# A change to a kernel

A Trainium2 kernel in raw Bass. Each change is traced through the code before it is run; then its result is given, and at the end why.

## The inputs

From the reference program:

~~~python
D_MODEL = 1024
BATCH = 1
SEQ = 512
DEPTH = 1
DEC_BATCH = 8
DEC_SEQ = 1
PAST_LEN = 4096
PAGE_SIZE = 128
N_META = 16
RWKV_WIDTH = D_MODEL // 2
RWKV_HEAD_DIM = 64
RWKV_HEADS = RWKV_WIDTH // RWKV_HEAD_DIM
DECAY_LORA = 64
AAA_LORA = 64
GATE_LORA = 128
SHIFT_WIDTH = 3 * RWKV_WIDTH + DECAY_LORA + AAA_LORA + GATE_LORA
LNX_EPS = 64e-5
RET_WIDTH = D_MODEL // 2
RET_HEADS = 4
RET_KEY_DIM = RET_WIDTH // RET_HEADS
RET_VAL_DIM = RET_WIDTH // RET_HEADS
RET_CHUNK = 128
ROPE_BASE = 10000.0
IN_WIDTH = SHIFT_WIDTH + 4 * RET_WIDTH + 2 * D_MODEL
N_GROUPS = 4
EXPERTS_PER_GROUP = 4
N_EXPERTS = N_GROUPS * EXPERTS_PER_GROUP
TOP_K = 2
EXPERT_FF = 256
RMS_EPS = 1e-6
kernel_name = "rwkv7_retention_hier_moe_step"
F32 = jnp.float32
_drawn_inputs = setup_inputs
def setup_inputs(seed: int = 0) -> dict:
    key = jax.random.key(seed)
    ks = jax.random.split(key, 40)
    n = lambda i, shape, s: jax.random.normal(ks[i], shape, F32) * s
    L = DEPTH
    return {
        'x_prompt': n(0, (BATCH, SEQ, D_MODEL), 1.0),
        'x_sample': n(1, (DEC_BATCH, DEC_SEQ, D_MODEL), 1.0),
        'state_wkv': n(2, (L, DEC_BATCH, RWKV_HEADS, RWKV_HEAD_DIM, RWKV_HEAD_DIM), 1.0),
        'state_shift': n(3, (L, DEC_BATCH, SHIFT_WIDTH), 1.0),
        'state_ret': n(4, (L, DEC_BATCH, RET_HEADS, RET_KEY_DIM, RET_VAL_DIM), 0.5),
        'meta_tokens': n(5, (N_META, D_MODEL), 1.0),
        'norm1_g': 1.0 + n(6, (L, D_MODEL), 0.05),
        'w_in': n(7, (L, D_MODEL, IN_WIDTH), D_MODEL ** -0.5),
        'shift_mu': jax.random.uniform(ks[8], (L, SHIFT_WIDTH), F32),
        'decay_w0': jax.random.uniform(ks[9], (L, RWKV_WIDTH), F32, -6.0, 1.0),
        'decay_up': n(10, (L, DECAY_LORA, RWKV_WIDTH), 0.1),
        'aaa_a0': n(11, (L, RWKV_WIDTH), 0.1),
        'aaa_up': n(12, (L, AAA_LORA, RWKV_WIDTH), 0.5 * AAA_LORA ** -0.5),
        'gate_up': n(13, (L, GATE_LORA, RWKV_WIDTH), GATE_LORA ** -0.5),
        'k_k': 0.85 + n(14, (L, RWKV_WIDTH), 0.05),
        'k_a': 1.0 + n(15, (L, RWKV_WIDTH), 0.05),
        'r_k': n(16, (L, RWKV_HEADS, RWKV_HEAD_DIM), 0.1),
        'lnx_w': 1.0 + n(17, (L, RWKV_WIDTH), 0.05),
        'lnx_b': n(18, (L, RWKV_WIDTH), 0.01),
        'w_branch_a': n(19, (L, RWKV_WIDTH, D_MODEL), RWKV_WIDTH ** -0.5),
        'w_branch_b': n(20, (L, RET_WIDTH, D_MODEL), RET_WIDTH ** -0.5),
        'w_out': n(21, (L, D_MODEL, D_MODEL), D_MODEL ** -0.5),
        'norm2_g': 1.0 + n(22, (L, D_MODEL), 0.05),
        'router_group_w': n(23, (L, D_MODEL, N_GROUPS), D_MODEL ** -0.5),
        'router_group_b': n(24, (L, N_GROUPS), 0.01),
        'router_expert_w': n(25, (L, D_MODEL, N_EXPERTS), D_MODEL ** -0.5),
        'router_expert_b': n(26, (L, N_EXPERTS), 0.01),
        'expert_w_gate': n(27, (L, N_EXPERTS, D_MODEL, EXPERT_FF), D_MODEL ** -0.5),
        'expert_w_up': n(28, (L, N_EXPERTS, D_MODEL, EXPERT_FF), D_MODEL ** -0.5),
        'expert_w_down': n(29, (L, N_EXPERTS, EXPERT_FF, D_MODEL), EXPERT_FF ** -0.5),
        'final_norm_g': 1.0 + n(30, (D_MODEL,), 0.05),
    }
def setup_inputs(seed=0):
    import zlib
    import numpy as np
    out = dict(_drawn_inputs(seed))
    spreads = {}
    factors = {'lnx_b': 5.41, 'router_group_b': 7.312, 'router_expert_b': 8.0}
    for name, (base, spread) in spreads.items():
        noise = np.random.default_rng([zlib.crc32(name.encode()), seed]).standard_normal(out[name].shape)
        drawn = base * np.exp(spread * noise) if base else spread * noise
        out[name] = jnp.asarray(drawn.astype(out[name].dtype))
    for name, factor in factors.items():
        out[name] = (out[name] * factor).astype(out[name].dtype)
    return out
~~~

## The kernel

This version passes the check below. Parts that the changes do not touch are left out, as marked.

~~~python
import math
from contextlib import ExitStack
import numpy as np
import concourse.bass as bass
from concourse import mybir
F32 = mybir.dt.float32
I32 = mybir.dt.int32
BF16 = mybir.dt.bfloat16
ALU = mybir.AluOpType
ACT = mybir.ActivationFunctionType
AX = mybir.AxisListType
P = 128
D = 1024
KD = D // P
META, SEQ, NB = 16, 512, 8
TP = META + SEQ
T = TP + NB
HT = T // 2
PAST = 4096
NP = 4
RH = 4
C = 64
CHUNKS = [(c * C, min(C, TP - c * C)) for c in range((TP + C - 1) // C)]
H = 32
LEVELS = [1, 2, 4, 8, 16]
DECAY = math.exp(-0.5)
EPS = 1e-6
LNX_EPS = 64e-5
NE, NG, EPG, FF = 16, 4, 4, 256
SLOTS = P
TT = (T + P - 1) // P
LASTT = T - (TT - 1) * P
CAP = 96
ROUNDS = (T + CAP - 1) // CAP
NPASS = NE * CAP // P
NWE = 6
UNUSED = 4096
LATE = 3
SHIFT_TILES = 14
RET0, GA0, GB0 = 14, 30, 38
def place_of(e):
    return NG * (e % EPG) + e // EPG
def expert_at(i):
    return EPG * (i % NG) + i // NG
VEC = {}
# ... lines 46 to 50 left out
NVEC = _n
CON = {}
# ... lines 53 to 60 left out
NCON = _n
NKEEP = CON["perm"][0]
NFIRST = CON["ones"][0]
def constants():
    t = np.zeros((P, NCON), np.float32)
    def put(name, a):
        o, w = CON[name]
        a = np.asarray(a, np.float32).reshape(a.shape[0], -1)
        t[:a.shape[0], o:o + w] = a
# ... lines 70 to 91 left out
    def half(b, r, c):
        return (r // (2 * b) == c // (2 * b)) & (r // b % 2 == 1) & (c // b % 2 == 0)
# ... lines 94 to 105 left out
    put("split", np.tile(np.stack(np.broadcast_arrays(p[:, None], np.arange(TT)[None] - UNUSED // P), 2), (1, 2, 1)))
# ... lines 107 to 109 left out
GAMMA = [float(1.0 - 2.0 ** (-5.0 - h)) for h in range(RH)]
RS = [0, 2 * P, TP]
RB = []
# ... lines 113 to 117 left out
NB_H = len(RB) // RH
PARTS = {"j_proj": 4, "j_bb": 2}
UNITS = [(p, p + 1, 0, HT) for p in range(NP)] + [(0, 2, HT, SEQ), (2, 4, HT, SEQ), (0, NP, SEQ, T)]
VAR = [(0, NP, 0, HT), (NP, NP + 2, HT, SEQ), (6, 7, SEQ, T)]
def order():
    def proj(m):
        return [("j_proj", m, 0), ("j_proj", m, 1)]
# ... lines 125 to 127 left out
    bigs += [(RET0 + 12 + h, hf) for h in range(RH) for hf in range(2)]
    behind = [[] for _ in range(len(bigs) + 1)]
    for h in range(RH):
        b = 6 * h + 6
# ... lines 132 to 141 left out
        for i, (j, hf) in zip((4, 4, 5, 5) if h == 0 else range(b - 5, b - 1), ropes):
            behind[i].append(("j_rope", j, hf))
    for h in range(RH - 1):
        behind[26 + 2 * h].append(("osq", h))
    s = [("sq", 0), ("sq", 1), ("j_norm", 0, 0), ("j_norm", 0, 1)]
    for i, (m, hf) in enumerate(bigs):
        s += [("j_proj", m, hf)] + behind[i]
    s += behind[len(bigs)]
    small = {}
    def put(n, hf, *steps):
        small.setdefault((n, hf), []).extend(steps)
    put(0, 0, ("osq", RH - 1), ("phase2",))
    for h in range(RH):
        put(h // 2, h % 2 if h < 2 else h % 2, ("j_orms", h, 0), ("j_orms", h, 1))
    for h, n in enumerate((1, 2, 3, 6)):
        put(n, 1, ("orn", h))
    put(3, 0, ("lora_in",))
    for p in range(NP):
        put((3, 4, 5, 7)[p], 0, ("kk_in", p))
        for hf in range(2):
            put((4, 5, 7, 8)[p], hf if p < 3 else 0, ("j_kkn", p, hf))
            put(8 + p, hf if p else 1, ("j_lora", "w", p, hf), ("j_lora", "a", p, hf))
            put(9 + p, hf, ("j_lora", "g", p, hf))
        put(9 + p, 1, ("scan", p))
        put(10 + p, 0, ("bon_in", p))
    for n, m in enumerate([12, 13, 4, 5, 6, 7, 0, 1, 2, 3, 8, 9, 10, 11]):
        for hf in range(2):
            s += [("j_proj", m, hf)] + small.get((n, hf), [])
    fill = []
    def parts(st, n):
        return [("pre", st, i) for i in range(n - 1)] + [st]
    for m in range(8):
        for st in proj(GB0 + m):
            fill += parts(st, PARTS["j_proj"])
        for hf in range(2):
            fill += parts(("j_bb", m, hf), PARTS["j_bb"])
    for m in range(8):
        for st in proj(GA0 + m):
            fill += parts(st, PARTS["j_proj"])
    side = []
    now, made = [0], [-9]
    def whole_job():
        return not fill or fill[0][0] == "pre" and fill[0][2] == 0
    def beside(n=1):
        out = []
        while side and n and not side[0][0].startswith("j_"):
            out.append(side.pop(0))
            made[0] = now[0]
            n -= 1
        return out
    def take(n, b=0):
        out = []
        for _ in range(n):
            if whole_job() and bonus and not (side and side[0][0].startswith("j_")):
                out += [bonus.pop(0), bonus.pop(0)]
            elif whole_job() and side and side[0][0].startswith("j_") and now[0] - made[0] >= 2:
                out.append(side.pop(0))
                if side and side[0][0] == "j_mean":
                    out.append(side.pop(0))
            elif b:
                out += beside()
                b -= 1
            if fill:
                out.append(fill.pop(0))
            now[0] += 1
        return out
    def prep(c, *what):
        return [(k, c, i) for k, i in what] if c < len(CHUNKS) else []
    def solved(c):
        if c < 0:
            return [], [], [], [], []
        w = CHUNKS[c][1]
        return ([("wk_r", c)], [("wk_sa", c)], [("wk_y", c)] if w > H else [], [("wk_sb", c)] if w > H else [],
                [("wk_s", c)])
# ... lines 216 to 219 left out
    def norms(g):
        n0, n1, _, _ = VAR[g]
        out = [("j_var", g)] + [("ln_r", g, i) for i in range(2 if g < 2 else 1)]
        for n in range(n0, n1):
            p0, p1, _, _ = UNITS[n]
            out += [("j_bc", n)] if g < 2 else [("ln_w", n, p0)]
            out += [("ln_b", n, p) for p in range(p0, p1 if g < 2 else 1)] + [("ln_g", n)]
        return out
    s += [("wk_e", 0)] + prep(0, ("wk_p", 0), ("wk_p", 1), ("wk_p", 2), ("wk_p", 3), ("wk_d", 0), ("wk_d", 1)) + take(6)
    for c in range(-1, len(CHUNKS) - 1):
        w = CHUNKS[c + 1][1]
        r, sa, y, sb, st = solved(c)
        if c == 5:
            side += [("j_mean", n) for n in range(NP)]
        lev = [b for b in LEVELS[1:] if b < w]
        if c == -1:
            bonus += [("j_bon", p, hf) for p in range(NP) for hf in range(2)]
        s += [("wk_a", c + 1)] + take(3, 1)
        s += [("wk_x", c + 1, 2)] + r + take(2, 1)
        s += [("wk_t", c + 1, 2), ("wk_k", c + 1)] + sa + ([("wk_sp", c)] if c >= 0 else [])
        s += ([("wk_e", c + 2)] if c + 2 < len(CHUNKS) else []) + take(2, 1)
        s += [("wk_x", c + 1, 4)] + y + take(1)
        s += [("wk_t", c + 1, 4)] + sb + prep(c + 2, ("wk_p", 0)) + take(2, 1)
        s += [("wk_x", c + 1, 8)] + st + prep(c + 2, ("wk_p", 1)) + take(2, 1)
        if c == 5:
            while not whole_job():
                s += take(1)
            assert not side, side
            s += [("j_var", 0)]
            side += norms(0)[1:]
        if c == len(CHUNKS) - 2:
            side[0:0] = [("j_mean", 4), ("j_mean", 5)]
            side += norms(1)
# ... lines 253 to 256 left out
    r, sa, _, _, st = solved(len(CHUNKS) - 1)
# ... lines 258 to 287 left out
STEPS = order()
JOBS = {s: n for n, s in enumerate([s for s in STEPS if s[0].startswith("j_")])}
SMALL = ("j_rope", "j_vt", "j_kt", "j_t4", "j_ros", "j_score", "j_orms", "j_lora", "j_kkn")
SLOT = {}
# ... lines 292 to 294 left out
ROPES = [s for s in STEPS if s[0] == "j_rope"]
KINDS = {"j_proj": "in", "j_bb": "bb"}
WTILES = []
# ... lines 298 to 300 left out
WIDX = {(k, m, h): n for n, (k, m, hs) in enumerate(WTILES) for h in hs}
NW = 3
def bank_of(step):
    return SLOT[step][0]
def hybrid_step(nc, I, O):
    with ExitStack() as ctx:
        E = ctx.enter_context
        sem_names = set()
        def sem(name):
            assert name not in sem_names
            sem_names.add(name)
            return E(nc.semaphore(name))
        NARENA = 51840
        arena = E(nc.sbuf_tensor("arena", [P, NARENA], F32))
        top = [0]
        def at(n, *dims, start=None):
            if start is None:
                start = top[0]
                top[0] += n
            assert start + n <= NARENA, (start, n)
            a = arena[:, start:start + n]
            if len(dims) == 2:
                return a.rearrange("p (a b) -> p a b", a=dims[0])
            if len(dims) == 3:
                return a.rearrange("p (a b c) -> p a b c", a=dims[0], b=dims[1])
            if len(dims) == 4:
                return a.rearrange("p (a b c d) -> p a b c d", a=dims[0], b=dims[1], c=dims[2])
            return a
# ... lines 329 to 350 left out
        fold = at(NB)
        top1 = top[0]
        top[0] = base
        r_f = at(NP * T, NP, T)
        k_f = at(NP * T, NP, T)
        v_f = at(NP * T, NP, T)
        wad = at(T)
        gd = at(T)
        tok2 = at(3 * NP * C, 3, NP, C, start=top[0] - 2 * T)
        tp2 = at(2 * NP * H, 2, NP, H, start=top[0] - 2 * T + 3 * NP * C)
        b_f = at(NP * T, NP, T)
        kk_f = at(NP * T, NP, T)
        w_out = at(KD * KD * P, KD, KD, P, start=base)
        ly = at(NP * T, NP, T)
        g_f = at(NP * T, NP, T)
        bon = at(NP * T, NP, T)
        dif = bon[:, 3, :]
        raw0 = top[0]
        raw = at(2 * (T + 1), 2, T + 1)
        top[0] = raw0
        ep = at(2 * NP * (C + 1), 2, NP, C + 1)
        en = at(NP * C, NP, C)
        ar = at(2 * NP * 2 * C, 2, NP, 2, C)
        bk = at(2 * 2 * NP * C, 2, 2, NP, C)
        bkp = at(2 * NP * C, 2, NP, C)
        tp = [at(2 * NP * H, 2, NP, H), tp2]
# ... lines 377 to 382 left out
        sa = at(NP * C, NP, C)
        st = at(2 * NP * C, 2, NP, C)
        stp = at(NP * C, NP, C)
        w_ba = [at(2048, KD // 2, NP, P, start=x) for x in (base - 4 * T - RH * T, raw0)]
        ws = at(2048, NP, NB, 64)
        smp0 = top[0]
        t1 = at(512, NB, 64)
        t2 = at(512, NB, 64)
        wsmp = at(NP * NB, NP, NB)
        top[0] = max(top[0], raw0 + 4096 + 6144)
        mg0 = top[0]
        merged = at(KD * T, KD, T)
        sga = at(KD * T, KD, T)
        sh = at(SHIFT_TILES * 9, SHIFT_TILES, 9)
        eps = at(1)
        lnx_eps = at(1)
        dummy = at(1)
        shs = at(SHIFT_TILES * NB, SHIFT_TILES, NB, start=smp0)
        shd = at(SHIFT_TILES * NB, SHIFT_TILES, NB, start=smp0 + SHIFT_TILES * NB)
        def k_tok(h, t0, t1, rows=P):
            return kv[0:rows, h, 0, t0 * P:t1 * P].rearrange("p (t v) -> p t v", v=P)
        def v_tok(h, t0, t1, rows=P):
            return kv[0:rows, h, 1, t0 * P:t1 * P].rearrange("p (t v) -> p t v", v=P)
        def cc(name, *dims, rows=P):
            o, w = CON[name]
            a = con[0:rows, o:o + w] if o < NKEEP else con1[0:rows, o - NKEEP:o - NKEEP + w]
            if len(dims) == 2:
                return a.rearrange("p (a b) -> p a b", a=dims[0])
            if len(dims) == 3:
                return a.rearrange("p (a b c) -> p a b c", a=dims[0], b=dims[1])
            return a
        def vv(name, i):
            o = VEC[name] + i
            return vec[:, o:o + 1]
        ident, bones, ones, perm = cc("ident"), cc("bones"), cc("ones"), cc("perm")
        psum = E(nc.psum_tensor("psum", [P, 4096], F32))
        def bank(b, n=512, rows=P):
            return psum[0:rows, 512 * b:512 * b + n]
# ... lines 421 to 427 left out
        s_dve = sem("s_dve")
# ... lines 429 to 433 left out
        s_shift = sem("s_shift")
# ... lines 435 to 458 left out
        s_px = sem("s_px")
# ... lines 460 to 470 left out
        s_st = sem("s_st")
# ... lines 472 to 482 left out
        def job(step):
            return JOBS[step]
        def job_done(eng, step):
            eng.wait_ge(s_job, JOBS[step] + 1)
        def job_read(eng, step):
            b, n = SLOT[step]
            eng.wait_ge(s_free[b], n + 1)
        def job_ps(step, n=HT, rows=P):
            return bank(SLOT[step][0], n, rows)
        def cols(hf):
            return slice(hf * HT, (hf + 1) * HT)
        NCH = len(CHUNKS)
        def un(a, n):
            p0, p1, c0, c1 = UNITS[n]
            return a[:, p0:p1, c0:c1]
        def un_ps(kind, n):
            p0, p1, c0, c1 = UNITS[n]
            return job_ps((kind, n), (p1 - p0) * (c1 - c0)).rearrange("t (p k) -> t p k", p=p1 - p0)
        NLEV = [sum(1 for b in LEVELS[1:] if b < w) for _, w in CHUNKS]
        def tiles_of(c):
            w = CHUNKS[c][1]
            return [(p, s, d, slice(64 * s + H * d, 64 * s + H * d + min(w, H)), slice(H * d, H * d + min(w, H)))
                    for p in range(NP) for s in range(2) for d in range(2) if H * d < w]
        LEV0 = [sum(NLEV[:c]) for c in range(NCH)]
        def wk(c, s):
            t0, w = CHUNKS[c]
            return t0, w, slice(64 * s, 64 * s + 64), slice(64 * s, 64 * s + w)
        def bc(a, n):
            return a.unsqueeze(len(a.shape)).broadcast_to(list(a.shape) + [n])
        def pairs(a):
            return a.unsqueeze(1).broadcast_to([a.shape[0], NP] + list(a.shape[1:]))
# ... lines 514 to 521 left out
        top[0] = a1 + 6144
# ... lines 523 to 532 left out
        top[0] = mg0 + 6144 + D
        NS = TT * (1 + NG)
# ... lines 535 to 551 left out
        top[0] = u_gone
# ... lines 553 to 557 left out
        top[0] = ug0
# ... lines 559 to 572 left out
        oneb = E(nc.sbuf_tensor("oneb", [P, P], BF16))
        trib = E(nc.sbuf_tensor("trib", [P, P], BF16))
        selb = E(nc.sbuf_tensor("selb", [P, TT, NE], BF16))
        onehot = E(nc.sbuf_tensor("onehot", [P, 2, TT, P], BF16))
        to_pass = E(nc.sbuf_tensor("to_pass", [P, 2 * TT, 2, NPASS], BF16))
        w_pass = E(nc.sbuf_tensor("w_pass", [P, 2 * TT, 3, NPASS], BF16))
        c_b = E(nc.sbuf_tensor("c_b", [P, 2 * TT, 3], BF16))
        lost = E(nc.sbuf_tensor("lost", [P, TT], F32))
        n_rounds = E(nc.sbuf_tensor("n_rounds", [P, 1], I32))
        ids = E(nc.sbuf_tensor("ids", [P, NPASS], I32))
        eps2 = E(nc.sbuf_tensor("eps2", [P, 1], F32))
        fs = E(nc.sbuf_tensor("fs", [P, TT + LATE + 1], F32))
        rs = E(nc.sbuf_tensor("rs", [P, TT + LATE], F32))
        kv_dram = nc.dram_tensor("kv_rows", [RH, P, 2, (TT - 1) * P], F32, kind="Internal").ap()
        kvt_dram = nc.dram_tensor("kv_last", [RH, LASTT, 2, P], F32, kind="Internal").ap()
# ... lines 588 to 591 left out
        u2_dram = nc.dram_tensor("u2_rows", [T, D], F32, kind="Internal").ap()
        x2_dram = nc.dram_tensor("x2_rows", [T, D], F32, kind="Internal").ap()
# ... lines 594 to 615 left out
        def rows_of(t):
            return LASTT if t == TT - 1 else P
        def u2_rows(t):
            return (yo if t // 2 == 1 else u2b)[0:rows_of(t), t % 2, :]
        def load_gu(eng, i):
            eng.dma_start(we[i % NWE][:, 0:4096], I["w_gu"][expert_at(i)]).then_inc(s_we[i % NWE], 16)
        def load_dn(eng, i):
            eng.dma_start(we[i % NWE][:, 4096:6144], I["w_dn"][expert_at(i)]).then_inc(s_wd[i % NWE], 16)
        def load_expert(eng, i):
            load_gu(eng, i)
            load_dn(eng, i)
# ... lines 627 to 665 left out
        def _(sp):
            def half_of_x(hf):
                for k in range(0, KD, 2):
                    sp.dma_start(u[:, k:k + 2, cols(hf)], I["x"][:, k:k + 2, cols(hf)]).then_inc(s_x[hf][k // 2], 16)
# ... lines 670 to 673 left out
            def tables():
                for dst, src in ((con[:, NFIRST + P:NKEEP], I["con"][:, NFIRST + P:NKEEP]), (con1, I["con"][:, NKEEP:NCON]), (shs, I["sh0"]), (up_wa, I["up_wa"]),
                                 (up_g, I["up_g"])):
                    sp.dma_start(dst, src).then_inc(s_load2, 16)
            def weights(i):
                kind, m, _ = WTILES[i]
                if i >= NW:
                    k0, m0, h0 = WTILES[i - NW]
                    job_done(sp, (k0, m0, h0[-1]))
                nk = KD if kind == "j_proj" else NP
                sp.dma_start(wt[:, i % NW, 0:nk, :], I["w_" + KINDS[kind]][m]).then_inc(s_w[i % NW], 16)
            for i in range(len(WTILES)):
# ... lines 686 to 704 left out
                if i == WIDX[("j_bb", 7, 0)] + NW:
                    job_done(sp, ("j_bb", 7, 1))
                    sp.dma_start(w_ba[0], I["w_ba"][0:4].rearrange("m p k c -> p m k c")).then_inc(s_ba[0], 16)
            sp.wait_ge(s_st, NCH + 1)
            sp.wait_ge(s_ps, 2 * NCH)
            sp.dma_start(w_ba[1], I["w_ba"][4:8].rearrange("m p k c -> p m k c")).then_inc(s_ba[1], 16)
            sp.dma_start(O["wkvp"], st[:, NCH % 2]).then_inc(s_out, 16)
            sp.wait_ge(s_raw, SHIFT_TILES)
            sp.dma_start(O["shift"], sh).then_inc(s_out, 16)
            sp.wait_ge(s_ws, NP)
# ... lines 715 to 734 left out
            def x2_out(t):
                sp.wait_ge(d_xc, t + 1)
                sp.dma_start(x2_dram[t * P:t * P + rows_of(t), :], x2t[0:rows_of(t), t, :]).then_inc(d_x2w, 16)
            def u2_out(t):
                sp.wait_ge(d_u2, t + 1)
                sp.dma_start(u2_dram[t * P:t * P + rows_of(t), :], u2_rows(t)).then_inc(d_u2w[t % 2], 16)
# ... lines 741 to 749 left out
        def _(pe):
            mm = nc.tensor.matmul
            def open_job(step):
                b, n = SLOT[step]
                if n:
                    pe.wait_ge(s_free[b], n)
                return job_ps(step)
# ... lines 757 to 773 left out
            for step in STEPS:
# ... lines 775 to 869 left out
                elif kind in ("j_kkn", "j_bon"):
                    _, p, hf = step
                    ps = open_job(step)
                    pe.wait_ge(s_kkt if kind == "j_kkn" else s_bont, p + 1)
                    mm(ps, bones, tmp[:, p, cols(hf)],
                       start=True, stop=True).then_inc(s_job, 1)
                elif kind == "j_bb":
                    products(step, NP, ret_o, PARTS[kind] - 1)
                elif kind == "wk_a":
# ... lines 879 to 882 left out
                    if c:
                        pe.wait_ge(s_tri, 3 * c)
                        pe.wait_ge(s_tt, LEV0[c])
                        pe.wait_ge(s_st, c)
                        pe.wait_ge(s_toks, 3 * c)
                    if c >= 2:
# ... lines 889 to 903 left out
                           start=True, stop=True)
                    for p, s, d, g, rd in tiles_of(c):
                        full = slice(64 * s, 64 * s + 64)
                        last = mm(psum[g, 2176 + H * p:2176 + H * p + n], bk[full, q, 0, p, rd], ar[full, q, p, 0, rd],
                                  start=True, stop=True)
                    last.then_inc(s_pab, 1)
                    for i in range(2):
                        b = 7 - i
                        if i == 1:
                            pe.wait_ge(s_abp, 2 * c + 1)
                        for p in range(NP):
                            src = v_f[:, p, t0:t0 + w] if i == 0 else bkp[:, 0, p, 0:w]
                            last = nc.tensor.transpose(bank(b, 512, w)[:, p * P:(p + 1) * P], src, ident)
# ... lines 917 to 950 left out
                elif kind == "wk_r":
                    c = step[1]
                    q = c % 2
                    pe.wait_ge(s_st, c + 1)
                    pe.wait_ge(s_toks, 3 * c + (5 if c + 1 < NCH else 3))
                    pe.wait_ge(s_tri, 3 * c + 3)
# ... lines 957 to 995 left out
                elif kind == "wk_s":
                    c = step[1]
                    q = c % 2
                    pe.wait_ge(s_sa, 2 * c + (2 if CHUNKS[c][1] > H else 1))
                    if c + 1 < NCH:
                        pe.wait_ge(s_toks, 3 * c + 6)
# ... lines 1002 to 1062 left out
                elif kind in ("j_ba", "j_out"):
# ... lines 1064 to 1066 left out
                    if kind == "j_ba":
                        pe.wait_ge(s_ba[m // 4], 16)
                        pe.wait_ge(s_ya, len(UNITS) if hf else NP)
                    else:
                        pe.wait_ge(s_wo[m // 4], 16)
# ... lines 1072 to 1123 left out
        SHIFT_ORDER = [s_[1] for s_ in STEPS if s_[0] == "j_proj" and s_[1] < SHIFT_TILES and s_[2] == 0]
        def shifted(m):
            return [r_f, k_f, v_f][m // 4][:, m % 4, :] if m < 12 else (wad, gd)[m - 12]
        @block.scalar
        def _(act):
            own = [0]
            def run(ins, s=None):
                if s is None:
                    own[0] += 1
                    ins.then_inc(s_act, 1)
                    act.wait_ge(s_act, own[0])
                else:
                    ins.then_inc(s, 1)
            def f(out, in_, fn=ACT.Copy, s=None, **kw):
                run(nc.scalar.activation(out, in_, fn, **kw), s)
            act.wait_ge(s_set, 2)
            f(dummy, eps, ACT.Sqrt)
            for step in STEPS:
# ... lines 1142 to 1147 left out
                if kind == "j_norm":
                    if step[2] == 0:
                        act.wait_ge(s_load, 32)
                    job_done(act, step)
                    f(tmp[:, 0, cols(step[2])], job_ps(step), ACT.Sqrt, scale=1.0 / D, bias=eps, s=free)
                elif kind == "j_proj":
                    _, m, hf = step
                    job_done(act, step)
                    if m < SHIFT_TILES:
                        i = SHIFT_ORDER.index(m)
                        if i == 0:
                            act.wait_ge(s_ph, 1)
                        if i >= 2:
                            act.wait_ge(s_shift, i - 1)
                        f(raw[:, i % 2, 1 + hf * HT:1 + (hf + 1) * HT], job_ps(step), s=free)
                        if hf:
                            job_read(act, ("j_proj", m, 0))
                            job_read(act, step)
                            f(sh[:, m, :], raw[:, i % 2, TP:TP + 9], s=s_raw)
                    elif m < RET0 + 12:
                        f(ret[:, m - RET0, cols(hf)], job_ps(step), s=free)
                    elif m < GA0:
                        f(ret[:, m - RET0, cols(hf)], job_ps(step), ACT.Sigmoid, s=s_sig)
                    elif m < GB0:
                        f(sga[:, m - GA0, cols(hf)], job_ps(step), ACT.Sigmoid, s=free)
                    else:
                        f(merged[:, m - GB0, cols(hf)], job_ps(step), ACT.Sigmoid, s=free)
                elif kind == "j_vt":
                    h = step[1]
                    job_done(act, step)
                    f(v_tok(h, 0, TT - 1), bank(bank_of(step)).rearrange("p (t v) -> p t v", t=TT - 1), s=free)
                elif kind == "j_t4":
                    h = step[1]
                    job_done(act, step)
                    ps = bank(bank_of(step), 2 * P, LASTT)
                    f(kv[0:LASTT, h, 1, (TT - 1) * P:TT * P], ps[:, 0:P])
                    f(k_smp[0:LASTT, h, :], ps[:, P:2 * P], s=free)
                elif kind == "j_ros":
                    job_done(act, step)
                    f(ret_o[:, step[1], TP:T], job_ps(step, NB), s=free)
                elif kind == "att":
                    b = step[1]
# ... lines 1190 to 1198 left out
                elif kind == "lora_in":
                    act.wait_ge(s_load2, 80)
                    act.wait_ge(s_shift, 2)
                    f(wad[0:64, :], wad[0:64, :], ACT.Tanh, s=s_lin)
                    f(gd, gd, ACT.Sigmoid, s=s_lin)
# ... lines 1204 to 1214 left out
                elif kind == "wk_e":
                    c = step[1]
                    t0, w, _, _ = wk(c, 0)
                    if c == 0:
                        act.wait_ge(s_bont, NP)
                        act.wait_ge(s_st, 1)
                    else:
                        act.wait_ge(s_ab, c)
# ... lines 1223 to 1305 left out
        def _(dve):
# ... lines 1307 to 1309 left out
            def run(ins, s=None):
                s = s_dve if s is None else s
                counts[s.name] = counts.get(s.name, 0) + 1
                ins.then_inc(s, 1)
                if s.name in alone:
                    dve.wait_ge(s, counts[s.name])
# ... lines 1316 to 1318 left out
            def tt(out, a, b, op=ALU.mult, s=None):
                run(v.tensor_tensor(out, a, b, op), s)
            def stt(out, a, sc_, b, op0, op1, s=None):
                run(v.scalar_tensor_tensor(out, a, sc_, b, op0, op1), s)
            def ts(out, a, s1, s2, op0, op1=None, s=None):
                run(v.tensor_scalar(out, a, s1, s2, op0, op1) if op1 is not None
                    else v.tensor_scalar(out, a, s1, None, op0), s)
# ... lines 1326 to 1329 left out
            for step in STEPS:
# ... lines 1331 to 1406 left out
                elif kind == "j_score":
# ... lines 1408 to 1413 left out
                    d = cc("dec", RH, TP, rows=n)[:, h, i0 - j * P:i1 - j * P]
                    tt(sc[0:n, n_ % 3, 0:i1 - i0], job_ps(step, i1 - i0, n), d, s=free)
                elif kind == "osq":
                    h = step[1]
# ... lines 1418 to 1422 left out
                        job_read(dve, ("j_proj", RET0 + 12 + h, q))
                    tt(ret_o[:, h, :], ret_o[:, h, :], ret[:, 12 + h, :])
                elif kind == "phase2":
                    dve.wait_ge(s_out, 16 * (1 + 2 * RH))
                    dve.wait_ge(s_att, len(RB))
                    run(v.memset(raw[:, :, 0:1], 0.0), s_ph)
                elif kind == "orn":
                    h = step[1]
                    job_read(dve, ("j_orms", h, 0))
                    job_read(dve, ("j_orms", h, 1))
                    run(v.reciprocal(tmp[:, h, :], tmp[:, h, :]))
                    tt(ret_o[:, h, :], ret_o[:, h, :], tmp[:, h, :], s=s_on)
                elif kind == "kk_in":
                    p = step[1]
                    ts(kk_f[:, p, :], k_f[:, p, :], vv("kk", p), None, ALU.mult)
                    tt(tmp[:, p, :], kk_f[:, p, :], kk_f[:, p, :], s=s_kkt)
                elif kind == "scan":
                    p = step[1]
                    for hf in range(2):
                        job_read(dve, ("j_lora", "w", p, hf))
                    run(v.tensor_tensor_scan(ly[:, p, 0:TP], cc("reset"), ly[:, p, 0:TP], 0.0, ALU.mult, ALU.add))
                elif kind == "j_kkn" and step[2]:
                    p = step[1]
                    for hf in range(2):
                        job_read(dve, ("j_kkn", p, hf))
                    ts(tmp[:, p, :], tmp[:, p, :], 1e-12, None, ALU.max)
                    run(v.reciprocal(tmp[:, p, :], tmp[:, p, :]))
                    tt(kk_f[:, p, :], kk_f[:, p, :], tmp[:, p, :])
                elif kind == "bon_in":
                    p = step[1]
                    for hf in range(2):
                        job_read(dve, ("j_lora", "a", p, hf))
                    ts(tmp[:, p, :], b_f[:, p, :], -1.0, vv("ka", p), ALU.add, ALU.mult)
                    stt(k_f[:, p, :], tmp[:, p, :], 1.0, k_f[:, p, :], ALU.add, ALU.mult)
                    tt(b_f[:, p, :], kk_f[:, p, :], b_f[:, p, :])
                    stt(tmp[:, p, :], r_f[:, p, :], vv("rk", p), k_f[:, p, :], ALU.mult, ALU.mult, s=s_bont)
                elif kind == "j_bon":
                    _, p, hf = step
                    job_done(dve, step)
                    tt(bon[:, p, cols(hf)], job_ps(step), v_f[:, p, cols(hf)], s=free)
                elif step == ("wk_e", 0):
                    run(v.memset(ep[:, :, :, 0:1], 1.0))
                    run(v.memset(psum[:, 3328:3584], 0.0))
                    run(v.memset(st[:, 0], 0.0), s_st)
                elif kind == "wk_p":
                    _, c, i = step
                    q = c % 2
                    t0, w, _, _ = wk(c, 0)
                    x = slice(t0, t0 + w)
                    if i == 0:
# ... lines 1473 to 1477 left out
                    elif i == 2:
                        stt(ar[:, q, :, 0, 0:w], kk_f[:, :, x], -1.0, ep[:, q, :, 0:w], ALU.mult, ALU.mult)
                    else:
                        tt(ar[:, q, :, 1, 0:w], r_f[:, :, x], ep[:, q, :, 1:w + 1], s=s_ab)
                elif kind == "wk_d":
                    _, c, i = step
                    q = c % 2
                    _, w, _, _ = wk(c, 0)
                    if c and i == 0:
                        dve.wait_ge(s_px, 3 * c)
                    tt(bkp[:, i, :, 0:w], bk[:, q, i, :, 0:w], bc(ep[:, q, :, w], w), s=s_abp)
                elif kind == "wk_a":
                    c = step[1]
# ... lines 1491 to 1528 left out
                elif kind == "wk_sp":
                    c = step[1]
                    q = c % 2
                    tt(stp, st[:, q], bc(ep[:, q, :, CHUNKS[c][1]], C), s=s_sp)
                elif kind == "wk_s":
                    c = step[1]
                    q = c % 2
                    dve.wait_ge(s_ps, 2 * c + 1)
                    tt(st[:, 1 - q], bank(7, 256).rearrange("t (p k) -> t p k", p=NP), stp, ALU.add, s=s_st)
                elif kind == "j_bb":
                    _, m, hf = step
                    job_read(dve, ("j_proj", GB0 + m, hf))
                    job_done(dve, step)
                    tt(merged[:, m, cols(hf)], job_ps(step), merged[:, m, cols(hf)], s=free)
                elif kind in ("sm_a", "j_sk", "sm_b", "j_sv", "sm_c", "sm_y", "j_sy", "sm_d"):
                    p = step[1]
                    def tok_bc(a):
                        return bc(a[:, p, TP:T], 64)
                    w_, a1, a2 = ws[:, p], t1, t2
                    eye = cc("eye").unsqueeze(1).broadcast_to([P, NB, 64])
# ... lines 1549 to 1600 left out
                elif kind in ("ln_w", "ln_b"):
# ... lines 1602 to 1605 left out
                    for q in [p] if n < 6 else range(p, p1):
                        x, y = tmp[:, q, c0:c1], ly[:, q, c0:c1]
                        if kind == "ln_w":
                            stt(y, y, vv("lnw", q), x, ALU.mult, ALU.mult)
                        else:
                            stt(y, y, vv("lnb", q), bon[:, q, c0:c1], ALU.add, ALU.add)
                elif kind == "ln_g":
                    n = step[1]
                    tt(un(ly, n), un(ly, n), un(g_f, n), s=s_ya)
                elif kind == "j_ba":
                    _, m, hf = step
                    job_done(dve, step)
                    if hf == 0:
                        for q in range(2):
                            job_read(dve, ("j_proj", GA0 + m, q))
                            job_read(dve, ("j_bb", m, q))
                    tt(sga[:, m, cols(hf)], job_ps(step), sga[:, m, cols(hf)], s=free)
                    job_read(dve, step)
                    tt(merged[:, m, cols(hf)], merged[:, m, cols(hf)], sga[:, m, cols(hf)], ALU.add, s=s_mg)
                elif kind == "j_out":
                    _, m, hf = step
                    dve.wait_ge(s_xr, 16)
                    job_done(dve, step)
                    tt(u[:, m, cols(hf)], job_ps(step), u[:, m, cols(hf)], ALU.add, s=free)
                elif kind == "rt_in":
                    run(v.memset(eps2[:, :], EPS))
                    run(v.tensor_scalar(lost[:, :], cc("valid"), -4096.0, 4096.0, ALU.mult, ALU.add))
                    run(v.memset(ssq, 1.0))
                    run(v.memset(lg, 0.0))
                    run(v.memset(cnt, 0.0))
# ... lines 1636 to 1670 left out
        NDV = 26
# ... lines 1672 to 1686 left out
        BLOCK = 32
        EVERY = 16 * NPASS // 2
        ADDS = [16 * len(range(q, NPASS - LATE, 2)) for q in range(2)]
        SUMS = NPASS - LATE
        def blocks(e):
            x = [(P * e + BLOCK * c) // CAP for c in range(P // BLOCK)]
            if x[0] == x[1] and x[2] == x[3]:
                return [(slice(64 * c, 64 * c + 64), x[2 * c]) for c in range(2)]
            return [(slice(BLOCK * c, BLOCK * c + BLOCK), x[c]) for c in range(P // BLOCK)]
        FIRST_LATE = NPASS - LATE
        def last_pass(i):
            return (CAP * (i + 1) - 1) // P
        def loads_of(b):
            return 16 * len(range(b, NE, NWE))
        assert LATE == 3
        def hht(e):
            return hhts[:, 1 if e == NPASS - 2 else 0]
        def down_bank(e):
            return 0 if e == NPASS - 2 else 6
        rounds = nc.values_load(n_rounds[0:1, 0:1], min_val=1, max_val=ROUNDS)
        with nc.Fori(0, rounds) as r:
            def at_least(eng, s, per, n):
                assert n > 0
                eng.wait_ge(s, r * per + n)
            with nc.Block() as block:
# ... lines 1712 to 1753 left out
                    def then(s, per, n):
                        at_least(pool, s, per, n)
                        pool.nop(nofuse=True)
                    def gather(e):
                        pool.indirect_dma_start(ug[:, e % 2, :], None, u2_dram,
                                                bass.IndirectOffsetOnAxis(ap=ids[:, e:e + 1], axis=0),
                                                bounds_check=T - 1, oob_is_err=False).then_inc(q_g[e % 2], 16)
# ... lines 1761 to 1789 left out
                    def back(j):
                        if j == LATE - 1:
                            then(z_half, 1, 1)
                        then(z_add[j], 1, 1)
                        e = FIRST_LATE + j
                        pool.indirect_dma_start(x2_dram, bass.IndirectOffsetOnAxis(ap=ids[:, e:e + 1], axis=0),
                                                late[:, j, :], None, bounds_check=T - 1,
                                                oob_is_err=False).then_inc(z_back, 16)
# ... lines 1798 to 1809 left out
                    def to_channels(e):
                        at_least(pe, q_g[e % 2], EVERY, 16 * (e // 2 + 1))
                        if e:
                            at_least(pe, q_ue, NPASS, e)
                        for k in range(KD):
                            last = nc.tensor.transpose(psum[:, P * k:P * (k + 1)], ug[:, e % 2, P * k:P * (k + 1)], ident)
                        last.then_inc(q_tr, 1)
# ... lines 1817 to 1839 left out
                    def hidden_in(e):
                        at_least(pe, q_h, NPASS, e + 1)
                        if e:
                            at_least(pe, q_hte, NPASS, e)
                        for f in range(2):
                            last = nc.tensor.transpose(bank(4)[:, P * f:P * f + P], hh[:, P * f:P * f + P], ident)
                        last.then_inc(q_ht, 1)
# ... lines 1847 to 1869 left out
                    def weights_in():
                        at_least(pe, q_wp, 1, 1)
                        for j in range(2 * TT):
                            last = mm(bank(5)[:, 3 * NPASS:6 * NPASS], onehot[:, j // TT, j % TT, :], w_pass[:, j],
                                      start=(j == 0), stop=(j == 2 * TT - 1))
                        last.then_inc(q_wsp, 1)
# ... lines 1876 to 1892 left out
                def _(act):
                    a = nc.scalar.activation
                    def gate(i):
                        at_least(act, q_gu, NPASS, i + 1)
                        if i:
                            at_least(act, q_h, NPASS, i)
                        a(sig, bank(2 + i % 2, FF), ACT.Sigmoid).then_inc(q_sig, 1)
                    def hidden_out(e):
                        at_least(act, q_ht, NPASS, e + 1)
                        if e == NPASS - 1:
                            at_least(act, q_dn, NPASS, e - 1)
                        a(hht(e).rearrange("p f t -> p (f t)"), bank(4, 256), ACT.Copy).then_inc(q_hte, 1)
                    def rows_out(e):
                        at_least(act, q_dn, NPASS, e + 1)
                        if e == 0:
                            at_least(act, q_ws, 1, 1)
                        if e >= 2:
                            at_least(act, q_yd[e % 2], ADDS[e % 2], 16 * (e // 2))
                        o = 512 * down_bank(e)
                        a(yo[:, e % 2, :], psum[:, o:o + 1024], ACT.Copy, scale=w_s[:, e:e + 1]).then_inc(q_yo, 1)
                    squares = [0]
                    def square(t):
                        x = xf[0:rows_of(t), t, :] if t < TT else late[:, t - TT, :]
                        n = x.shape[0]
                        if t < TT:
                            at_least(act, z_x[t], 16, 16)
                        else:
                            at_least(act, z_add[t - TT], 1, 1)
                        if squares[0]:
                            at_least(act, z_ss, TT + LATE, squares[0])
                        a(junk[0:n], x, ACT.Square, scale=D ** -0.5, accum_out=fs[0:n, t:t + 1]).then_inc(z_ss, 1)
                        squares[0] += 1
                    roots = [0]
                    def root(t):
                        n = rows_of(t) if t < TT else P
                        roots[0] += 1
                        at_least(act, z_ss, TT + LATE, roots[0])
                        a(rs[0:n, t:t + 1], fs[0:n, t:t + 1], ACT.Sqrt, bias=eps2[0:n, :]).then_inc(z_rt, 1)
# ... lines 1931 to 1936 left out
                    def table(fn):
                        if tables[0]:
                            at_least(act, z_sq, 3, tables[0])
                        a(dummy, eps2[:, :], fn).then_inc(z_sq, 1)
                        tables[0] += 1
# ... lines 1942 to 1972 left out
                    def tt(out, x, y, op, s):
                        v.tensor_tensor(out, x, y, op).then_inc(s, 1)
                    def rows_in(e):
                        at_least(dve, q_tr, NPASS, e + 1)
                        tt(ue[:, e % 2], psum[:, 0:1024].rearrange("p (k t) -> p k t", k=KD),
                           bc(vec[:, o2:o2 + KD], P), ALU.mult, q_ue)
                    steps = [0]
                    def run(ins):
                        steps[0] += 1
                        ins.then_inc(q_dv, 1)
                        at_least(dve, q_dv, NDV, steps[0])
                    def mul(out, x, y):
                        run(v.tensor_tensor(out, x, y, ALU.mult))
# ... lines 1986 to 2026 left out
                    def hidden(e):
                        at_least(dve, q_sig, NPASS, e + 1)
                        if e:
                            at_least(dve, q_ht, NPASS, e)
                        b = bank(2 + e % 2)
                        tt(hh, b[:, 0:FF], sig, ALU.mult, q_h1)
                        at_least(dve, q_h1, NPASS, e + 1)
                        tt(hh, b[:, FF:2 * FF], hh, ALU.mult, q_h)
                    norms = [0]
                    def normed(t):
                        norms[0] += 1
                        x = xf[0:rows_of(t), t, :] if t < TT else late[:, t - TT, :]
                        y = x if t < TT else fin[t - TT]
                        n = x.shape[0]
                        at_least(dve, z_rt, TT + LATE, norms[0])
                        v.reciprocal(rs[0:n, t:t + 1], rs[0:n, t:t + 1]).then_inc(z_rc, 1)
                        at_least(dve, z_rc, TT + LATE, norms[0])
                        v.scalar_tensor_tensor(y, x, rs[0:n, t:t + 1], g_row[0:n, :], ALU.mult, ALU.mult).then_inc(z_y, 1)
                    def summed(j):
                        e = FIRST_LATE + j
                        at_least(dve, q_dn, NPASS, e + 1)
                        o = 512 * down_bank(e)
                        v.scalar_tensor_tensor(late[:, j, :], psum[:, o:o + 1024], w_s[:, e:e + 1], late[:, j, :], ALU.mult,
                                               ALU.add).then_inc(z_add[j], 1)
# ... lines 2051 to 2091 left out
    def tiles(w):
        return c(w.reshape(w.shape[0] // P, P, w.shape[1] // P, P).transpose(2, 1, 0, 3))
# ... lines 2094 to 2106 left out
def host_outputs(o):
    r = {}
    r["wkvp"] = o["wkvp"].reshape(2, 64, 4, 64).transpose(2, 0, 3, 1).reshape(1, 1, 8, 64, 64)
    r["wkvs"] = o["wkvs"].reshape(2, 64, 4, 8, 64).transpose(3, 2, 0, 4, 1).reshape(1, 8, 8, 64, 64)
    sh = o["shift"].transpose(2, 1, 0).reshape(9, 14 * P)
    r["shiftp"], r["shifts"] = sh[0].reshape(1, 1, -1), sh[1:].reshape(1, 8, -1)
    r["retp"] = o["retp"].transpose(1, 0, 2)[None, None]
    r["rets"] = o["rets"].transpose(2, 1, 0, 3)[None]
    return r
OUTS = {"y": (T, D), "wkvp": (P, NP, 64), "shift": (P, SHIFT_TILES, 9), "retp": (P, RH, P),
        "wkvs": (P, NP, NB, 64), "rets": (P, RH, NB, P)}
def kernel(**inputs):
    import concourse.bacc as bacc
    from concourse.bass_utils import run_bass_kernel_spmd
    nc = bacc.Bacc("TRN2", target_bir_lowering=False, num_devices=1)
    arrays = host_inputs({n: np.asarray(a) for n, a in inputs.items()})
    ins = {n: nc.dram_tensor(f"in_{n}", a.shape, F32, kind="ExternalInput").ap() for n, a in arrays.items()}
    outs = {n: nc.dram_tensor(f"out_{n}", s, F32, kind="ExternalOutput").ap() for n, s in OUTS.items()}
    hybrid_step(nc, ins, outs)
    r = run_bass_kernel_spmd(nc, [{f"in_{n}": a for n, a in arrays.items()}], core_ids=[0]).results[0]
    o = host_outputs({n: r[f"out_{n}"] for n in OUTS})
    y = r["out_y"]
    return (y[None, META:TP], y[TP:T, None], o["wkvp"], o["shiftp"], o["retp"], o["wkvs"], o["shifts"], o["rets"])
~~~

## The check

Each version is built for the chip and then run in the instruction-level simulator with its race detector on. The run must end, and the outputs must be finite and agree with the reference within bounds. A version can fail by a data race, a semaphore race, a deadlock, NaN or inf, wrong values, a read of memory that it has not written, or a refusal by the build. The simulator fills memory that was never written with NaN and refuses most reads of bytes that still belong to an earlier tile.

## Change 1, to the kernel above

~~~diff
--- before.py
+++ after.py
@@ -147,23 +147,26 @@
     for i, (m, hf) in enumerate(bigs):
         s += [("j_proj", m, hf)] + behind[i]
     s += behind[len(bigs)]
+    def prep(c, *what):
+        return [(k, c, i) for k, i in what] if c < len(CHUNKS) else []
     small = {}
     def put(n, hf, *steps):
         small.setdefault((n, hf), []).extend(steps)
     put(0, 0, ("osq", RH - 1), ("phase2",))
     for h in range(RH):
         put(h // 2, h % 2 if h < 2 else h % 2, ("j_orms", h, 0), ("j_orms", h, 1))
-    for h, n in enumerate((1, 2, 3, 6)):
+    for h, n in enumerate((1, 2, 4, 5)):
         put(n, 1, ("orn", h))
-    put(3, 0, ("lora_in",))
+    put(2, 0, ("lora_in",))
     for p in range(NP):
-        put((3, 4, 5, 7)[p], 0, ("kk_in", p))
+        put(3 + p, 0, ("kk_in", p))
         for hf in range(2):
-            put((4, 5, 7, 8)[p], hf if p < 3 else 0, ("j_kkn", p, hf))
-            put(8 + p, hf if p else 1, ("j_lora", "w", p, hf), ("j_lora", "a", p, hf))
-            put(9 + p, hf, ("j_lora", "g", p, hf))
-        put(9 + p, 1, ("scan", p))
-        put(10 + p, 0, ("bon_in", p))
+            put(3 + p, hf, ("j_lora", "w", p, hf), ("j_lora", "a", p, hf))
+            put(7 + p, hf, ("j_kkn", p, hf))
+            put(11 + p // 2, p % 2, ("j_lora", "g", p, hf))
+        put((3, 6, 6, 6)[p], 1, ("scan", p))
+        put(11 + p // 2, p % 2, ("bon_in", p))
+    put(13, 0, ("wk_e", 0), *prep(0, ("wk_p", 0), ("wk_p", 1), ("wk_p", 2), ("wk_p", 3), ("wk_d", 0), ("wk_d", 1)))
     for n, m in enumerate([12, 13, 4, 5, 6, 7, 0, 1, 2, 3, 8, 9, 10, 11]):
         for hf in range(2):
             s += [("j_proj", m, hf)] + small.get((n, hf), [])
@@ -205,8 +208,6 @@
                 out.append(fill.pop(0))
             now[0] += 1
         return out
-    def prep(c, *what):
-        return [(k, c, i) for k, i in what] if c < len(CHUNKS) else []
     def solved(c):
         if c < 0:
             return [], [], [], [], []
@@ -225,7 +226,7 @@
             out += [("j_bc", n)] if g < 2 else [("ln_w", n, p0)]
             out += [("ln_b", n, p) for p in range(p0, p1 if g < 2 else 1)] + [("ln_g", n)]
         return out
-    s += [("wk_e", 0)] + prep(0, ("wk_p", 0), ("wk_p", 1), ("wk_p", 2), ("wk_p", 3), ("wk_d", 0), ("wk_d", 1)) + take(6)
+    s += take(6)
     for c in range(-1, len(CHUNKS) - 1):
         w = CHUNKS[c + 1][1]
         r, sa, y, sb, st = solved(c)
@@ -366,8 +367,6 @@
         bon = at(NP * T, NP, T)
         dif = bon[:, 3, :]
         raw0 = top[0]
-        raw = at(2 * (T + 1), 2, T + 1)
-        top[0] = raw0
         ep = at(2 * NP * (C + 1), 2, NP, C + 1)
         en = at(NP * C, NP, C)
         ar = at(2 * NP * 2 * C, 2, NP, 2, C)
@@ -393,6 +392,7 @@
         mg0 = top[0]
         merged = at(KD * T, KD, T)
         sga = at(KD * T, KD, T)
+        raw = at(2 * (T + 1), 2, T + 1, start=mg0 + KD * T)
         sh = at(SHIFT_TILES * 9, SHIFT_TILES, 9)
         eps = at(1)
         lnx_eps = at(1)
@@ -1169,9 +1169,9 @@
                     elif m < GA0:
                         f(ret[:, m - RET0, cols(hf)], job_ps(step), ACT.Sigmoid, s=s_sig)
                     elif m < GB0:
-                        f(sga[:, m - GA0, cols(hf)], job_ps(step), ACT.Sigmoid, s=free)
+                        f(sga[:, m - GA0, cols(hf)], job_ps(step), ACT.Tanh, scale=0.5, s=free)
                     else:
-                        f(merged[:, m - GB0, cols(hf)], job_ps(step), ACT.Sigmoid, s=free)
+                        f(merged[:, m - GB0, cols(hf)], job_ps(step), ACT.Tanh, scale=0.5, s=free)
                 elif kind == "j_vt":
                     h = step[1]
                     job_done(act, step)
@@ -1426,6 +1426,9 @@
                     dve.wait_ge(s_out, 16 * (1 + 2 * RH))
                     dve.wait_ge(s_att, len(RB))
                     run(v.memset(raw[:, :, 0:1], 0.0), s_ph)
+                    run(v.memset(ep[:, :, :, 0:1], 1.0))
+                    run(v.memset(psum[:, 3328:3584], 0.0))
+                    run(v.memset(st[:, 0], 0.0), s_st)
                 elif kind == "orn":
                     h = step[1]
                     job_read(dve, ("j_orms", h, 0))
@@ -1460,10 +1463,6 @@
                     _, p, hf = step
                     job_done(dve, step)
                     tt(bon[:, p, cols(hf)], job_ps(step), v_f[:, p, cols(hf)], s=free)
-                elif step == ("wk_e", 0):
-                    run(v.memset(ep[:, :, :, 0:1], 1.0))
-                    run(v.memset(psum[:, 3328:3584], 0.0))
-                    run(v.memset(st[:, 0], 0.0), s_st)
                 elif kind == "wk_p":
                     _, c, i = step
                     q = c % 2
@@ -1539,7 +1538,7 @@
                     _, m, hf = step
                     job_read(dve, ("j_proj", GB0 + m, hf))
                     job_done(dve, step)
-                    tt(merged[:, m, cols(hf)], job_ps(step), merged[:, m, cols(hf)], s=free)
+                    stt(merged[:, m, cols(hf)], merged[:, m, cols(hf)], 1.0, job_ps(step), ALU.add, ALU.mult, s=free)
                 elif kind in ("sm_a", "j_sk", "sm_b", "j_sv", "sm_c", "sm_y", "j_sy", "sm_d"):
                     p = step[1]
                     def tok_bc(a):
@@ -1619,14 +1618,14 @@
                         for q in range(2):
                             job_read(dve, ("j_proj", GA0 + m, q))
                             job_read(dve, ("j_bb", m, q))
-                    tt(sga[:, m, cols(hf)], job_ps(step), sga[:, m, cols(hf)], s=free)
+                    stt(sga[:, m, cols(hf)], sga[:, m, cols(hf)], 1.0, job_ps(step), ALU.add, ALU.mult, s=free)
                     job_read(dve, step)
                     tt(merged[:, m, cols(hf)], merged[:, m, cols(hf)], sga[:, m, cols(hf)], ALU.add, s=s_mg)
                 elif kind == "j_out":
                     _, m, hf = step
                     dve.wait_ge(s_xr, 16)
                     job_done(dve, step)
-                    tt(u[:, m, cols(hf)], job_ps(step), u[:, m, cols(hf)], ALU.add, s=free)
+                    stt(u[:, m, cols(hf)], job_ps(step), 0.5, u[:, m, cols(hf)], ALU.mult, ALU.add, s=free)
                 elif kind == "rt_in":
                     run(v.memset(eps2[:, :], EPS))
                     run(v.tensor_scalar(lost[:, :], cc("valid"), -4096.0, 4096.0, ALU.mult, ALU.add))
~~~

### Trace

1. The hunks in order.
 - `order()`: `prep` moves up. `orn` goes to n = 1, 2, 4, 5, `lora_in` to (2,0), and `kk_in p` to (3+p,0). `j_lora` w/a go to 3+p, `j_kkn` to 7+p, and `j_lora` g and `bon_in` to 11 and 12. The scans go to (3,1) and (6,1). The `wk_e 0`, `wk_p` and `wk_d` steps of chunk 0 go to (13,0).
 - The tail keeps only `take(6)`.
 - Arena: `raw` leaves `raw0`, where it lay over `ep`, and starts at `mg0 + KD*T`, over `sga`.
 - ACT: the gates of GA0 and GB0 become `Tanh` with scale 0.5.
 - DVE: three memsets (`ep` column 0, `psum[:, 3328:3584]`, `st[:, 0]`) move from `("wk_e", 0)` to `phase2`. `s_st` goes with the last.
 - DVE: `j_bb` and `j_ba` become (gate+1)*psum. `j_out` multiplies by 0.5.

2. Gate arithmetic. tanh(x/2)+1 = 2·sigmoid(x). `merged` becomes 2·sig·b, `sga` becomes 2·sig·a, their sum is twice the old one, and `j_out` computes 0.5*psum + u. The product is linear, so the factors cancel. The `s_sig` branch for `ret` keeps `Sigmoid`. Each `scalar_tensor_tensor` has one PSUM tensor and one SBUF tensor, with fp32 output in SBUF. The Trainium skill (PSUM page) allows at most one tensor input from PSUM on the Vector engine, and that holds. Correct values.

3. Who owns `tmp[:, h]`? `orn` 0..3 are at (1,1), (2,1), (4,1), (5,1). `kk_in` 0..3 are at (3,0), (4,0), (5,0), (6,0). Each `orn h` precedes `kk_in h` on DVE. `j_kkn p` at 7+p reads after `s_kkt` p+1, and its DVE part ends at (10,1) for p=3. `bon_in` 0..3 are at (11,0), (11,1), (12,0), (12,1), later than every `j_kkn`. No overlap.

4. Are the sources of the small steps ready? The tile order is 12,13,4,5,6,7,0,1,2,3,8,9,10,11. `k_f[p]` is tile 4+p at n=2+p, and `kk_in p` is at n=3+p: ready on DVE. `lora_in` at (2,0) waits for `s_shift` 2, that is tiles 12 and 13, both finished at n=1: no cycle. `r_f[p]` is at n=6+p, at most 9, before `bon_in`. `scan 0` at (3,1) follows both `j_lora w 0` entries, because their `put` calls come first. Scans 1..3 at (6,1) follow n=4..6. `bon_in` waits for `j_lora a`. All closed by position plus `job_read`, ACT's wait for `s_shift` 2 and DVE's own waits in `run`.

5. `raw` over `sga`. `raw` is 2*537 = 1074 words and covers `sga` tiles 0, 1 and a few words of 2. GA0 jobs follow all GB0 and `j_bb` entries in `fill`, and ACT by then has waited at `wk_e` for later `s_ab` values, which DVE posts after its last shift. The memset of column 0 is in `phase2`, and the first ACT write waits for `s_ph` 1. `sh` is allocated after `sga`, so its start is unchanged. `merged` does not overlap `raw`, so early GB0 writes are harmless.

6. The moved memsets. `ep` no longer shares bytes with `raw`, so column 0 survives the shift phase. `st` is set once, and `s_st` = 1 at `phase2` still meets `wk_e 0` and the `c+1` wait of `wk_r`. `psum[:, 3328:3584]` is the upper half of bank 6. Could a small job in (0,0)..(13,0) use bank 6? `SLOT` is assigned in left-out lines, so this cannot be decided; it stays a minor risk.

7. ACT at `wk_e 0`: it waits for `s_bont` 4, posted by `bon_in 3` at (12,1), and `s_st` 1. Both come earlier in DVE's order, so there is no deadlock at (13,0). `wk_p` reads `kk_f`, `r_f`, `k_f` and `b_f`, all final by then. `wk_d 0` skips the `s_px` wait at c=0. `tok2` lies over `wad` and `gd`, but `wk_p` and `wk_d` do not write it.

8. What else did the old position of `wk_p 0` order? `s_ab` = 1 comes from `tt(ar[:, q, :, 1, 0:w], ..., s=s_ab)`. Previously that followed every `j_proj` of the shift phase on DVE, so `s_ab` 1 also meant that `v_f` was complete. Now the sequence is (j_proj 11, hf 0), wk_e, wk_p 0..3, wk_d 0..1, (j_proj 11, hf 1). `shifted(11)` is `v_f[:, 3, :]`.

9. When is `v_f[:, 3]` written? ACT fills `raw[:, 13 % 2]` in two halves and waits `s_shift >= i - 1`, one count per tile. The temporary `dif` is a whole row of `bon`. The DVE shift body is left out, but one count per tile, full-width `shifted(m)` and the full-width temporary point to one shift after hf 1. That is after `s_ab` 1 and both `s_abp` counts are posted. If the shift went half by half, columns 0..63 would be written at (13,0) and the hazard would close; no printed line shows this.

10. The reader. PE at `wk_a 0` runs `src = v_f[:, p, t0:t0 + w] if i == 0`, with t0=0, w=64, p=0..3, into bank 7. The printed waits before it sit under `if c:` or `if c >= 2:`, and the `s_abp` wait comes only at i == 1. Four lines stand between the branch head and `if c:`, with room for the index names and a wait such as `s_ab`; lines 889 to 903 are also unseen. Any `s_ab` or `s_abp` wait is now satisfied before the last shift.

11. Does another path order PE behind that shift? Between (j_proj 11, hf 1) and `wk_a 0` there is only `take(6)`. `bonus` is empty and `take(6)` takes nothing from `side`, so these are four parts of GB0 hf 0 and two of hf 1. Their `open_job` waits are on `s_free`, posted by ACT when it evacuates a `j_proj`, and ACT has no wait there for shift 14. ACT's write of tile 11 waits only for `s_shift` 12. Later chunks are safe, as `wk_a 1` waits for `s_tri` 3 and other later counts. For chunk 0 nothing printed orders DVE's write of `v_f[:, 3, 0:64]` with PE's read. The diff adds no wait on `s_shift` in PE.

12. Weighing. Gate algebra, `tmp` reuse, the new place of `raw` and the semaphore counts hold. The most probable first failure is the unordered pair on `v_f[:, 3]` between DVE's last shift and PE's transpose in `wk_a 0`. A stale read could also give NaN or wrong values, but the race detector would meet the pair on any schedule. What tempers the forecast is an unseen PE wait or a half-by-half shift. The bank 6 memset is a second possible race.

Verdict before the run: it fails with a data race (chance of passing: 36 in 100).

### Result

The version failed with a data race.

~~~text
RaceCondition: Single-core race (core 0)
READ(arena) without proper synchronization with prior op WRITE(arena) which is DVE instruction #269, but this READ is only synchronized with DVE instructions through #263.
Prior Instruction I-6643 : DVE TensorScalarPtr wait:S[s_dve]>=120 out=[dt.float32@arena_set+20317:[[51840, 128], [1, 528]]] in=[dt.float32@arena_set+32109:[[51840, 128], [1, 528]], dt.float32@arena_set+1710:[[51840, 128], [1, 1]], dt.float32@arena_set+47711:[[51840, 128], [1, 528]]] op0=AluOpType.mult reverse0=False op1=AluOpType.add reverse1=False apply_transpose=False is_tensor_scalar_addr=False is_scalar_tensor_tensor=True is_tensor_tensor_scan=False negate_second_output=False  update:S[s_shift]++1
Current Instruction I-1436 :  PE Matmult out=[dt.float32@psum_set+3968:[[4096, 64], [1, 128]]] in=[dt.float32@arena_set:[[51840, 128], [1, 128]], dt.float32@arena_set+20317:[[51840, 128], [1, 64]]] start_tensor_calc=True stop_tensor_calc=True is_transpose=True tile_size=(128, 64) tile_position=(0, 0)  update:S[s_px]++1
~~~

## Trying a fix

Steps 8 to 11 found this fault. Prior DVE #269 is the shift of tile 11 into `v_f[:, 3]`, the instruction that adds to `s_shift`; the current PE transpose in `wk_a 0` writes column 3968 = 7·512 + 384, so p=3, and is ordered only through #263.

~~~diff
--- before.py
+++ after.py
@@ -881,4 +881,5 @@
                     q = c % 2
                     pe.wait_ge(s_ab, c + 1)
+                    pe.wait_ge(s_shift, SHIFT_TILES)
                     if c:
                         pe.wait_ge(s_tri, 3 * c)
~~~

`s_shift` gains one per tile, as the ACT wait for `i - 1` shows, so the count 14 orders every shift before the PE reads of `wk_a 0`. The last shift precedes this step in the program and needs nothing from it, so no deadlock should arise. The moved memsets come before the reported read and raised no message. What remains is a later hidden race, perhaps over a PSUM bank or over `raw` and `sga`. Chance of passing: 82 in 100.

The patched version passed the check.

The pass confirms that the `s_shift` wait closes the reported race and that count 14 is reached without deadlock; the patched version was not run on a chip. The placement adds more order than needed: lines 904 to 908 of `wk_a 0` multiply `bk` by `ar`, read no `v_f`, and now also wait for the last shift. For later chunks the wait is already met. The shift body is left out: the message shows one post for tile 11, and one post for every tile is inferred from the ACT wait.

## Why change 1 failed

Engines are ordered only by semaphores, and unsynchronised access to the same memory is a real hazard: the Trainium skill (architecture page) states it. Before the change, `wk_p` and `wk_d` of chunk 0 stood behind every shift on DVE, so the PE wait `pe.wait_ge(s_ab, c + 1)`, printed in the context of the patch, covered `v_f` too. After the change DVE posts `s_ab` 1 before the shift of tile 11, so the same wait no longer covers `v_f[:, 3]`. A chip has no such order either and could read stale `v_f`; not run.

The trace in hindsight. The forecast was right, and steps 8 to 11 decided it.

Step 9 inferred one full-width shift from left-out code; the message confirms 528 columns and one `s_shift` increment. Step 10 could not exclude an unseen PE wait; the message shows that none covered #269. Step 11's path through `s_free` is likewise settled.

Step 6 left `SLOT` and bank 6 open, and step 12 called the memset "a second possible race". The patched version still has that memset in `phase2`, and the simulator reported nothing; the chip is not run.

To carry over. When a step that posts a semaphore moves earlier in one engine's order, list every buffer that both this engine and the waiters on that count use, where at least one of them writes it, and every PSUM bank that both use, reads included. Check that each use by this engine that must come first still comes before the post or is ordered in another way.
